# A change to a kernel

A Trainium2 kernel in Tile. Each change is traced through the code before it is run; then its result is given, and at the end why.

## The inputs

From the reference program:

~~~python
D_MODEL = 1024
BATCH = 1
SEQ = 1024
DEPTH = 2
N_META = 16
D_MIX = 1024
FOURIER_HEADS = 4
FOURIER_HEAD_DIM = 64
D_FOURIER = FOURIER_HEADS * FOURIER_HEAD_DIM
POOL_WINDOWS = (2, 4, 8, 16)
N_POOL_GROUPS = 4
POOL_GROUP_DIM = 64
D_POOL = N_POOL_GROUPS * POOL_GROUP_DIM
MLA_HEADS = 4
QK_NOPE_DIM = 128
QK_ROPE_DIM = 64
V_HEAD_DIM = 128
D_ATTN = MLA_HEADS * V_HEAD_DIM
Q_LORA_RANK = 384
KV_LORA_RANK = 256
ROPE_THETA = 10000.0
QUERY_BLOCK = 128
NORM_EPS = 1e-6
IN_SIZES = (D_FOURIER, D_FOURIER, D_POOL, D_POOL, Q_LORA_RANK, KV_LORA_RANK, QK_ROPE_DIM, D_ATTN)
D_IN = 2 * D_FOURIER + 2 * D_POOL + Q_LORA_RANK + KV_LORA_RANK + QK_ROPE_DIM + D_ATTN
DEPTH_2 = 1
PLE_DIM = 256
N_BRANCHES = 4
BRANCH_WIDTH = D_MODEL // 4
HEAD_DIM = 64
N_HEADS = BRANCH_WIDTH // HEAD_DIM
S5_GROUP_CH = 16
S5_GROUPS = BRANCH_WIDTH // S5_GROUP_CH
S5_STATE = 64
RWKV_DECAY_LORA = 64
RWKV_AAA_LORA = 64
RWKV_GATE_LORA = 128
D_FF = 4 * D_MODEL
QBLOCK = 128
LN_EPS = 1e-5
def setup_inputs(seed=0):
    out = dict(first_inputs(seed))
    for name, value in second_inputs(seed + 1).items():
        if name != "x":
            out[name + "_2"] = value
    return out
def setup_inputs(seed=0):
    import zlib
    import numpy as np
    out = dict(_drawn_inputs(seed))
    spreads = {}
    factors = {'q_norm_w': 3.501, 'kv_norm_w': 2.747}
    for name, (base, spread) in spreads.items():
        noise = np.random.default_rng([zlib.crc32(name.encode()), seed]).standard_normal(out[name].shape)
        drawn = base * np.exp(spread * noise) if base else spread * noise
        out[name] = __import__('jax').numpy.asarray(drawn.astype(out[name].dtype))
    for name, factor in factors.items():
        out[name] = (out[name] * factor).astype(out[name].dtype)
    return out
~~~

## The kernel

This version passes the check below. Parts that the changes do not touch are left out, as marked.

~~~python
import math
from contextlib import ExitStack, contextmanager
import numpy as np
import concourse.bacc as bacc
import concourse.bass as bass
import concourse.tile as tile
from concourse import bass_utils, mybir
from concourse.masks import make_identity
from concourse._compat import with_exitstack
F32 = mybir.dt.float32
F32R = mybir.dt.float32r
AF = mybir.ActivationFunctionType
ALU = mybir.AluOpType
AX = mybir.AxisListType
PSUM = bass.MemoryType.PSUM
DRAM = bass.MemoryType.DRAM
P = 128
NM = 16
L1 = 1040
LP = 1044
CH = 348
W = 1048
NCHUNK = [(0, 348), (348, 348), (696, 348)]
TCHUNK = [(0, 512), (512, 512)]
# ... lines 25 to 30 left out
NSLOT = 29
NTEMP = 11
NWEIGHT = 6
NLOAD = 2
class Core:
    def __init__(self, ctx, tc):
        self.tc = tc
# ... lines 38 to 43 stand in the diff
        nc = self.nc
        self.ident = self.cp.tile([P, P], F32, name="ident")
        make_identity(nc, self.ident)
        self.ones = self.cp.tile([P, P], F32, name="ones")
        nc.vector.memset(self.ones, 1.0)
        self.eps = {}
        for v in (1e-6, 1e-5, 64e-5, 0.0):
            self.eps[v] = self.cp.tile([P, 1], F32, name=self.nm("eps"))
            nc.vector.memset(self.eps[v], v)
    @contextmanager
    def phase(self, name):
        old = self.cp
# ... lines 56 to 66 stand in the diff
    def slot(self, s, dt=F32):
        return self.pool.tile([P, W], dt, tag="s", name=self.nm(s), bufs=NSLOT)
    def temp(self, s, dt=F32):
        return self.pool.tile([P, W], dt, tag="t", name=self.nm(s), bufs=NTEMP)
# ... lines 71 to 79 stand in the diff
        return t
    def feed(self, us):
        self.debt += us
        while self.filler is not None and self.debt > 0:
            t = next(self.filler, None)
            if t is None:
                self.filler = None
# ... lines 87 to 97 left out
        lo = new(s + "l", F32R)
        self.split(hi[:, :n], lo[:, :n], src[:, :n])
        return hi, lo
    def weight(self, s, ap):
        part, k, m = ap.shape
        n = k * m
        new = lambda x, dt: self.pool.tile([P, 1040], dt, tag="w", name=self.nm(x), bufs=NWEIGHT)
        raw, hi, lo = new(s, F32), new(s + "h", F32R), new(s + "l", F32R)
        self.nc.sync.dma_start(out=raw[:part, :n].rearrange("p (k m) -> p k m", k=k), in_=ap)
        self.split(hi[:part, :n], lo[:part, :n], raw[:part, :n])
        return (
            hi[:part, :n].rearrange("p (k m) -> p k m", k=k),
            lo[:part, :n].rearrange("p (k m) -> p k m", k=k),
        )
    def mm3(self, out, a, b, start, stop):
        mm = self.nc.tensor.matmul
# ... lines 114 to 135 stand in the diff
                for o, (lo, n) in zip(out, chunks):
                    t = slice(off + lo, off + lo + n)
                    self.mm3(o, (wh[:, k, :], wl[:, k, :]), (xh[:, t], xl[:, t]), k == 0, k == len(x) - 1)
        if before is not None:
            before()
        for out, evac in zip(outs, evacs):
            for c, (lo, n) in enumerate(chunks):
                evac(c, lo, n, out[c])
    def squares(self, tiles, n, off=0):
# ... lines 145 to 154 left out
    def inv_root(self, dst, acc, n, d, eps, floor=None, heads=None):
# ... lines 156 to 159 left out
        r = self.cp.tile([P, 2 * 9], F32, tag="ir", name=self.nm("ir"), bufs=2)
        ps = self.bank("ms")
# ... lines 162 to 164 left out
        nc.scalar.activation(r[:m, : nt * e], ps[:m, : nt * e], AF.Sqrt, bias=self.eps[eps][:m], scale=1.0 / d)
        if floor is not None:
            nc.vector.tensor_scalar(r[:m, : nt * e], r[:m, : nt * e], floor, None, ALU.max)
        nc.vector.reciprocal(r[:m, : nt * e], r[:m, : nt * e])
        per = 512 // m
        for j0 in range(0, nt, per):
            ps = self.bank("mb")
            k = min(per, nt - j0)
            for j in range(j0, j0 + k):
                o = ps[:, (j - j0) * m : (j - j0 + 1) * m]
                col = r[:m, j * e : (j + 1) * e]
                lhs = col.to_broadcast([m, P]) if e == 1 else col.unsqueeze(2).to_broadcast([m, 2, 64])
                nc.tensor.matmul(o, lhs, self.ident[:m, :m], start=True, stop=True)
            nc.scalar.copy(dst[:, j0 * m : j0 * m + k * m], ps[:, : k * m])
class Fourier:
    def __init__(self, c, a, l):
# ... lines 181 to 185 left out
        self.cw = c.cp.tile([P, 512], F32, name=c.nm("fcw"), tag="fcw")
        for t in range(2):
            ps = c.bank("fw")
# ... lines 189 to 198 left out
    def fold(self, x):
# ... lines 200 to 208 left out
        for i, (src, op) in enumerate(((p_, ALU.add), (m_, ALU.subtract), (p_, ALU.subtract), (m_, ALU.add))):
# ... lines 210 to 214 left out
        self.folds.append(f)
    def finish(self, gate):
        c, nc, a = self.c, self.c.nc, self.a
        y = [c.temp("fy") for t in range(2)]
        for par in range(2):
            z01 = (c.temp("fzh", F32R), c.temp("fzl", F32R))
            z2 = c.temp("fz2", F32R)
            z = [(z01[0][:, :512], z01[1][:, :512]), (z01[0][:, 512:1024], z01[1][:, 512:1024]), (z2[:, :512], z2[:, 512:1024])]
            tabs = []
            for n in range(3):
# ... lines 225 to 233 stand in the diff
                            ps[:87, s * 256 + t * P : s * 256 + (t + 1) * P],
                            self.folds[t][par * 2 + s][:, n * 87 : (n + 1) * 87],
                            self.cw[:, (t * 2 + s) * P : (t * 2 + s + 1) * P],
                            start=True,
                            stop=True,
# ... lines 239 to 246 stand in the diff
                    for n in range(3):
                        c.mm3(
                            pab[s][:, :262],
                            (z[n][0][:87, zs], z[n][1][:87, zs]),
                            (tabs[n][:87, th], tabs[n][:87, tl]),
                            n == 0,
                            n == 2,
                        )
                b = c.cp.tile([P, 262], F32, name=c.nm("fb"), tag="fb", bufs=1)
                nc.scalar.copy(b, pab[1][:, :262])
                pa = pab[0]
# ... lines 258 to 264 left out
        for t in range(2):
            nc.gpsimd.tensor_tensor(gate[t][:, :L1], gate[t][:, :L1], y[t][:, :L1], ALU.mult)
            nc.vector.memset(gate[t][:, L1:LP], 0.0)
def pool_prep(c, t, x, pconst):
    nc = c.nc
    xp, s, s2 = c.temp("pxp"), c.temp("ps"), c.temp("ps2")
    if t == 0:
        pad = 4
        nc.vector.memset(xp[:, 0:pad], 0.0)
        nc.vector.memset(xp[:, pad + L1 : W], 0.0)
        nc.scalar.copy(xp[:, pad : pad + L1], x[:, :L1])
        nc.vector.memset(s[:, 0:1], 0.0)
        nc.vector.tensor_tensor(s[:, 1:W], xp[:, 0 : W - 1], xp[:, 1:W], ALU.add)
        nc.vector.tensor_copy(s2[0:64, pad : pad + L1], s[0:64, pad : pad + L1])
        nc.vector.tensor_tensor(
            s2[64:128, pad : pad + L1], s[64:128, pad - 1 : pad - 1 + L1], s[64:128, pad + 1 : pad + 1 + L1], ALU.add
        )
        off = pad
    else:
        nc.vector.tensor_tensor(s2[:, 1:L1], x[:, 0 : L1 - 1], x[:, 1:L1], ALU.add)
        nc.vector.tensor_copy(s2[:, 0:1], x[:, 0:1])
        nc.vector.tensor_copy(s2[:, L1 : L1 + 1], x[:, L1 - 1 : L1])
        nc.vector.tensor_tensor(xp[:, 2 : L1 + 1], s2[:, 0 : L1 - 1], s2[:, 2 : L1 + 1], ALU.add)
        nc.vector.tensor_copy(xp[:, 0:2], s2[:, 0:2])
        nc.vector.tensor_copy(xp[:, L1 + 1 : L1 + 3], s2[:, L1 - 1 : L1 + 1])
        nc.vector.tensor_tensor(s[:, 4 : L1 + 3], xp[:, 0 : L1 - 1], xp[:, 4 : L1 + 3], ALU.add)
        nc.vector.tensor_copy(s[:, 0:4], xp[:, 0:4])
        nc.vector.tensor_copy(s[:, L1 + 3 : L1 + 7], xp[:, L1 - 1 : L1 + 3])
        s2 = c.temp("ps2")
        nc.vector.tensor_copy(s2[0:64, :L1], s[0:64, 3 : L1 + 3])
        nc.vector.tensor_tensor(s2[64:128, 1:L1], s[64:128, 0 : L1 - 1], s[64:128, 8 : L1 + 7], ALU.add)
# ... lines 296 to 298 left out
    nc.vector.memset(y[:, L1:LP], 0.0)
    nc.vector.scalar_tensor_tensor(
        y[:, 8 : L1 - 8],
        s2[:, off + 8 : off + L1 - 8],
        pconst[:, t * 17 + 16 : t * 17 + 17],
        x[:, 8 : L1 - 8],
# ... lines 305 to 307 left out
    for q, (u, v) in enumerate(((0, 8), (L1 - 8, L1))):
        k = t * 17 + q * 8
        nc.vector.tensor_tensor(y[:, u:v], s2[:, off + u : off + v], pconst[:, k : k + 8], ALU.mult)
        nc.vector.tensor_tensor(y[:, u:v], y[:, u:v], x[:, u:v], ALU.subtract)
    return y
def pool_finish(c, a, l, ys, gate, pscale):
    nc = c.nc
    w = c.weight("pw", a["pool_w"][l])
    for t in range(2):
        x = c.split_new("py", ys[t], LP, c.temp)
        g = gate[t]
        def evac(i, lo, n, ps, g=g, t=t):
# ... lines 320 to 322 left out
        c.proj((w[0][:, t : t + 1, :], w[1][:, t : t + 1, :]), [x], NCHUNK, evac)
# ... lines 324 to 330 left out
class Mla:
    SCALE = (128 + 64) ** -0.5
    def __init__(self, c, a, l, last):
# ... lines 334 to 338 left out
        self.groups = [q[i : i + g] for i in range(0, len(q), g)]
    def normed(self, ts, w, d):
        c, nc = self.c, self.c.nc
        r = c.temp("r")
        c.inv_root(r, c.squares(ts, LP), LP, d, 1e-6)
        for i, t in enumerate(ts):
            nc.vector.scalar_tensor_tensor(t[:, :LP], t[:, :LP], w[:, i : i + 1], r[:, :LP], ALU.mult, ALU.mult)
        return ts
    def prepare_keys(self, ckv, kr, kvw):
        c = self.c
        self.kvn = [c.split_new("kn", t, LP) for t in self.normed(ckv, kvw, 256)]
        tab = (c.load("cos", self.a["rope_cos"]), c.load("sin", self.a["rope_sin"]))
        kro = c.temp("kro")
        rope(c, kro, kr, LP, tab)
        self.kr = c.split_new("kr", kro, LP)
    def prepare_queries(self, cq, qw):
        c = self.c
        self.qn = [c.split_new("qn", t, LP, c.temp) for t in self.normed(cq, qw, 384)]
        self.tab = (c.load("cos", self.a["rope_cos"]), c.load("sin", self.a["rope_sin"]))
    def queries(self):
# ... lines 359 to 361 left out
        def rotary(pr):
# ... lines 363 to 366 left out
            c.proj(wq, self.qn, NCHUNK, evac_qr)
            qro = c.temp("qro")
            rope(c, qro, qr, LP, self.tab)
            for e in range(2):
                q2 = c.slot("q2", F32R)
                me, ot = (slice(0, 64), slice(64, 128)) if e == 0 else (slice(64, 128), slice(0, 64))
                nc.scalar.copy(q2[me, :LP], qro[me, :LP])
                nc.vector.tensor_tensor(q2[ot, :LP], qro[me, :LP], q2[me, :LP].bitcast(F32), ALU.subtract)
                self.qrope[2 * pr + e] = (q2, me)
        def plain(h):
# ... lines 377 to 383 left out
            c.proj(wq, self.qn, NCHUNK, evac_q)
# ... lines 385 to 390 left out
    def values(self, pr, vt):
        c, l = self.c, self.l
        wv = c.weight("wv", self.a["w_v"][l, pr])
        s = [c.slot("v", F32R) for _ in range(5)]
        for kt in range(9):
            ps = c.bank("v")
            ts = slice(kt * KT, (kt + 1) * KT)
            for k in range(2):
                kh, kl = self.kvn[k]
                c.mm3(ps[:KT, :256], (kh[:, ts], kl[:, ts]), (wv[0][:, k, :], wv[1][:, k, :]), k == 0, k == 1)
            if kt < 8:
                o = (kt % 4) * 256
                hi, lo = s[kt // 4][:KT, o : o + 256], s[2 + kt // 4][:KT, o : o + 256]
            else:
                hi, lo = s[4][:KT, 0:256], s[4][:KT, 256:512]
            c.split(hi, lo, ps[:KT, :256])
            vt.append((hi, lo))
            yield
    def keys(self, h, out):
        c = self.c
        wk = c.weight("wk", self.a["w_k"][self.l, h])
        new = c.slot if h % 2 == 0 else c.side
        kh, kl = new("kh", F32R), new("kl", F32R)
        out[h] = (kh, kl)
        for lo, n in NCHUNK:
            t = slice(lo, lo + n)
            ps = c.bank("k")
            for k in range(2):
                xh, xl = self.kvn[k]
                c.mm3(ps[:, :n], (wk[0][:, k, :], wk[1][:, k, :]), (xh[:, t], xl[:, t]), k == 0, k == 1)
            c.split(kh[:, t], kl[:, t], ps[:, :n])
            yield
    def scores(self, h, k, q0, n, tiles):
# ... lines 424 to 450 stand in the diff
        c, nc = self.c, self.c.nc
        gn = sum(n for _, n in grp)
        g0 = grp[0][0]
        kb = 512 // gn
        per = W // gn // kb * kb
        pts = {}
# ... lines 457 to 463 stand in the diff
        po = None
        def transposes(b):
            kts = list(range(b * kb, min(9, (b + 1) * kb)))
            if kts[0] % per == 0:
                pts["hl"] = (c.temp("pth", F32R), c.temp("ptl", F32R))
            hi, lo = pts["hl"]
            pt = c.bank("pt")
            x = 0
            for kt in kts:
                for (q0, n), (p, mx) in zip(grp, tiles):
                    nc.tensor.transpose(pt[:KT, x : x + n], p[:n, kt * KT : (kt + 1) * KT], c.ident[:n, :n])
# ... lines 475 to 477 left out
            for j, kt in enumerate(kts):
# ... lines 479 to 486 left out
        for b in range(nb + d):
            if b < nb:
                transposes(b)
            if b >= d:
                if po is None:
                    po = c.bank("po")
# ... lines 493 to 495 left out
            yield
    def attend(self, gate, late):
        ks, vts = {}, {0: [], 1: []}
        self.queries()
        for _ in self.keys(0, ks):
            pass
        for _ in self.values(0, vts[0]):
            pass
        lag = 3
        work, waiting = [], []
        slot = 0
        credit = 0.0
# ... lines 508 to 518 stand in the diff
                nb = -(-9 // (512 // sum(n for _, n in grp)))
                rate = (nb + 3) / (3 * len(grp))
                for q0, n in grp:
                    for _ in self.scores(h, ks[h], q0, n, tiles):
                        slot += 1
                        while waiting and waiting[0][0] <= slot:
                            work.append(waiting.pop(0)[1])
                        credit = min(credit + rate, 3.0) if work else 0.0
                        while work and credit >= 1.0:
                            if next(work[0], 0) == 0:
# ... lines 529 to 535 stand in the diff
                for s in side:
                    for _ in s:
                        pass
        for g in work + [w for _, w in waiting]:
            for _ in g:
                pass
def first_half(c, a, vec, pconst):
# ... lines 543 to 545 left out
    for l in range(2):
        last = l == 1
        nw = vec[:, l * 8 : l * 8 + 8]
        v0 = 24 + l * 7
        qw, kvw, pscale = vec[:, v0 : v0 + 3], vec[:, v0 + 3 : v0 + 5], vec[:, v0 + 5 : v0 + 7]
        hx = []
        acc = None
        def normed_part(t, k, w, n, hx):
# ... lines 554 to 559 left out
            hx.append((hi, lo))
# ... lines 561 to 569 left out
        ws = []
        if l == 0:
            for k in range(8):
                t = c.slot("h")
                nc.sync.dma_start(out=t[:, :LP], in_=src[k])
                if k in (0, 2):
                    ws.append(c.weight("wi", a["w_in"][l, 7 + k // 2]))
                normed_part(t, k, nw, LP, hx)
            del t
        else:
            hx = h_new
            acc = h_acc
            ws = [c.weight("wi", a["w_in"][l, 7 + f]) for f in range(2)]
        r = c.cp.tile([P, LP], F32, name=c.nm("r"), tag="r", bufs=1)
        def project(f, silu=False, w=None):
# ... lines 585 to 590 left out
            if w in ws:
                return t, evac
            c.proj(w, hx, NCHUNK, evac)
            return t
        at = Mla(c, a, l, last)
        mspill = c.dr.tile([4, P, LP], F32, name=f"mspill{l}")
        first = [project(7 + f, w=ws[f]) for f in range(2)]
        c.proj_side_by_side(
            ws, hx, NCHUNK, [e for _, e in first], before=lambda: c.inv_root(r, acc, LP, 1024, 1e-6)
        )
        ckv = [t for t, _ in first]
        del first, ws
        ws = []
# ... lines 604 to 610 left out
        py = [pool_prep(c, t, project(2 + t), pconst) for t in range(2)]
        fo.finish(fg)
        for k in range(2):
            nc.sync.dma_start(out=mspill[k], in_=fg[k][:, :LP])
        pg = [project(12 + f, True) for f in range(2)]
        pool_finish(c, a, l, py, pg, pscale)
        for k in range(2):
            nc.sync.dma_start(out=mspill[2 + k], in_=pg[k][:, :LP])
# ... lines 619 to 624 left out
        lo0, n0, chunks = (0, LP, NCHUNK) if not last else (NM, 1024, TCHUNK)
        mx = [None] * 8
        def split_mix(k, t):
            hi, lo = c.slot("mh", F32R), c.slot("ml", F32R)
            c.split(hi[:, lo0 : lo0 + n0], lo[:, lo0 : lo0 + n0], t[:, lo0 : lo0 + n0])
            mx[k] = (hi, lo)
        def late(gi):
            for k in range(7):
                if k // 3 == gi:
                    split_mix(k, c.load("mx", mspill[k]) if k < 4 else gate[k - 4])
                    yield
# ... lines 636 to 640 left out
        nxt = vec[:, 8:16]
        spill = c.dr.tile([8, P, LP], F32, name=f"spill{l}") if not last else None
        for f in range(8):
# ... lines 644 to 648 left out
            c.proj(w, mx, chunks, evac, off=lo0)
            if last:
                h_new.append(n_)
                square(n_, n0)
            else:
                nc.sync.dma_start(out=spill[f], in_=n_[:, :LP])
                normed_part(n_, f, nxt, LP, h_new)
        del mx, gate
# ... lines 657 to 660 left out
    fw = vec[:, 16:24]
# ... lines 662 to 665 left out
def attn_consts(c, a):
    t = c.cp.tile([P, 896], F32R, name="attn_const")
# ... lines 668 to 675 left out
class Heads:
    def __init__(self, c, project, wv, h, fox, consts, f_bias=None):
# ... lines 678 to 681 left out
        ws = [c.weight(name + "v", wv[i][:, :, :nv]) for i in range(2)]
        self.v = []
        ff = c.cp.tile([P, 32], F32, name=c.nm("ff"), tag="ff", bufs=1) if fox else None
        for kt in range(8):
            if kt % 4 == 0:
                hi, lo = c.slot("vh", F32R), c.slot("vl", F32R)
            ps = c.bank("v")
            ts = slice(kt * P, (kt + 1) * P)
            for k in range(8):
                w = [x[:, k % 4, :] for x in ws[k // 4]]
# ... lines 692 to 696 left out
            self.v.append((hi[:, o], lo[:, o]))
# ... lines 698 to 700 left out
    def pair(self, p):
        c, nc = self.c, self.c.nc
        half = (slice(0, 64), slice(64, 128))
        qs = [c.slot("qa", F32R) for _ in range(2)]
        ks = [c.slot("ka", F32R) for _ in range(2)]
# ... lines 706 to 714 left out
        def evac_k(i, lo, n, ps):
            t = slice(lo, lo + n)
            for e in range(2):
                me, ot = half[e], half[1 - e]
                nc.scalar.copy(ks[e][me, t], ps[me])
                nc.scalar.copy(ks[e][ot, t], ps[me])
                nc.vector.tensor_tensor(kl[me, t], ps[me], ks[e][me, t].bitcast(F32), ALU.subtract)
# ... lines 722 to 724 left out
        return [((qs[e], half[e]), (ks[e], kl)) for e in range(2)]
    def forget(self, ff, bias):
        c, nc = self.c, self.c.nc
        x, e, u, l = c.temp("fx"), c.temp("fe"), c.temp("fu"), c.temp("fl")
        for i in range(2):
            ps = c.bank("ft")
            for j in range(4):
                kt = 4 * i + j
                nc.tensor.transpose(ps[:4, j * P : (j + 1) * P], ff[:, kt * 4 : kt * 4 + 4], c.ident)
            nc.scalar.activation(x[:4, i * 512 : (i + 1) * 512], ps[:4, :], AF.Identity, bias=bias)
# ... lines 735 to 737 left out
        nc.scalar.activation(e, e, AF.Exp, scale=-1.0)
# ... lines 739 to 743 left out
        nc.vector.tensor_tensor_scan(e, self.k["ones"][:4, 0:1].to_broadcast([4, n]), x, 0.0, ALU.mult, ALU.add)
# ... lines 745 to 749 left out
    def scores(self, qk, h, i):
# ... lines 751 to 754 left out
        parts = []
        for lo in range(0, n, 512):
            m = min(512, n - lo)
            ks = slice(lo, lo + m)
            o = c.bank("sc")[:, :m]
            nc.tensor.matmul(o, qa[:, qs], ka[:, ks], start=True, stop=False)
# ... lines 761 to 763 left out
            if self.fox:
                nc.tensor.matmul(o, self.k["sel"][:, h * P : (h + 1) * P], self.c2[:, ks], start=False, stop=False)
            nc.tensor.matmul(o, qa[me, qs], kl[me, ks], start=False, stop=True)
            parts.append((lo, m, o))
        return parts, n
    def weights(self, qk, h, i):
        c, nc = self.c, self.c.nc
        parts, n = self.scores(qk, h, i)
        p = c.temp("p")
        if self.fox:
            mx = c.cp.tile([P, 6], F32, name=c.nm("mx"), tag="mx", bufs=8)
            for x, (lo, m, ps) in enumerate(parts):
                nc.vector.tensor_reduce(mx[:, x : x + 1], ps, AX.X, ALU.max, negate=True)
            if len(parts) == 2:
                nc.vector.tensor_tensor(mx[:, 0:1], mx[:, 0:1], mx[:, 1:2], ALU.min)
            for x, (lo, m, ps) in enumerate(parts):
                nc.scalar.activation(
                    p[:, lo : lo + m], ps, AF.Exp, bias=mx[:, 0:1], accum_out=mx[:, 2 + x : 3 + x]
                )
            if len(parts) == 2:
                nc.vector.tensor_tensor(mx[:, 2:3], mx[:, 2:3], mx[:, 3:4], ALU.add)
            nc.vector.reciprocal(mx[:, 4:5], mx[:, 2:3])
            nc.vector.tensor_scalar(p[:, :n], p[:, :n], mx[:, 4:5], None, ALU.mult)
        else:
            r = c.temp("rest")
            for lo, m, ps in parts:
# ... lines 790 to 792 left out
            nc.vector.tensor_tensor_scan(
                r[:, n:0:-1], r[:, n:0:-1], self.k["ones"][:, 0:1].to_broadcast([P, n]), 1.0, ALU.mult, ALU.mult
# ... lines 795 to 797 left out
    def output(self, h, tiles, ptiles, y):
# ... lines 799 to 801 left out
        po = c.bank("po")
        pts = {}
        def transposes(b):
# ... lines 805 to 807 left out
            pt = c.bank("pt")
            x = 0
            o = (b % 2) * 512
            for kt in range(2 * b, min(nk, 2 * b + 2)):
                x0 = x
                for i, p in zip(tiles, ptiles):
                    if kt <= i:
                        nc.tensor.transpose(pt[:, x : x + P], p[:, kt * P : (kt + 1) * P], c.ident)
# ... lines 816 to 828 left out
        for b in range(nb + d):
# ... lines 830 to 833 left out
            yield
        nc.scalar.copy(y[h // 2][(h % 2) * 64 : (h % 2) * 64 + 64, g0 * P : g0 * P + gn], po[:64, :gn])
        yield
    def attend(self, y):
        pending, left = None, 0
        for h in range(4):
            if h % 2 == 0:
                qk = self.pair(h // 2)
            for tiles in ((6, 7), (4, 5), (2, 3), (0, 1)):
                ptiles = []
                for j, i in enumerate(tiles):
                    ptiles.append(self.weights(qk[h % 2], h, i))
                    if pending is not None:
                        share = -(-left // (len(tiles) - j))
                        for _ in range(share):
# ... lines 849 to 852 left out
        for _ in pending:
            pass
def rwkv_consts(c, a):
# ... lines 856 to 859 left out
    k = {n: t[:, i * P : (i + 1) * P] for i, n in enumerate(names)}
    k.update(bd64=k["bdmask"], eye16=t[:, 640:896])
    return k
class Rwkv:
    DEC = math.exp(-0.5)
    def __init__(self, c, a, project, vec, consts):
        self.c, self.a, self.project, self.vec, self.k = c, a, project, vec, consts
        nc = c.nc
        self.wa2 = c.cp.tile([P, 512], F32, name="wa2")
# ... lines 869 to 873 left out
    def shifted(self, f, j, new):
# ... lines 875 to 881 left out
        nc.vector.scalar_tensor_tensor(
            x[:, :1024], d[:, :1024], self.vec["mu"][:, j : j + 1], t[:, 1:1025], ALU.mult, ALU.add
        )
        return x
    def headsum(self, src, evac):
        c, nc = self.c, self.c.nc
        for lo in (0, 512):
            ps = c.bank("hs")
            nc.tensor.matmul(ps, self.k["bd64"], src[:, lo : lo + 512], start=True, stop=True)
            evac(slice(lo, lo + 512), ps)
    def prepare(self, p):
        c, nc, vec = self.c, self.c.nc, self.vec
        col = lambda n: vec[n][:, p : p + 1]
# ... lines 895 to 897 left out
        for lo in (0, 512):
            t = slice(lo, lo + 512)
            ps = c.bank("lw")
            nc.tensor.matmul(ps, self.wa2[0:64, p * P : p * P + P], self.wa[0:64, t], start=True, stop=True)
            nc.scalar.activation(cs[:, t], ps, AF.Sigmoid, bias=col("w0"))
            ps = c.bank("la")
            nc.tensor.matmul(ps, self.wa2[64:128, p * P : p * P + P], self.wa[64:128, t], start=True, stop=True)
            nc.scalar.activation(al[:, t], ps, AF.Sigmoid, bias=col("a0"))
# ... lines 906 to 911 left out
        nc.scalar.activation(e1[:, 1:1025], cs[:, T], AF.Exp, scale=-self.DEC)
        nc.scalar.activation(e2[:, T], cs[:, T], AF.Exp, scale=self.DEC)
        self.lam = c.cp.tile([P, 16], F32, name=c.nm("lam"), tag="lam", bufs=2)
# ... lines 915 to 920 left out
        nc.vector.reciprocal(rn[:, T], rn[:, T])
# ... lines 922 to 934 left out
        ar = [c.slot("ar") for _ in range(2)]
# ... lines 936 to 946 left out
    def block_inverse(self, ut):
# ... lines 948 to 960 left out
        for i in range(14, -1, -1):
            n = 15 - i
            t = tmp[:, : n * n].rearrange("p (j c) -> p j c", j=n)
            nc.vector.tensor_tensor(
                t, u[:, i, i + 1 : 16].unsqueeze(2).to_broadcast([64, n, n]), x[:, i + 1 : 16, i + 1 : 16], ALU.mult
            )
            nc.vector.tensor_reduce(x[:, i, i + 1 : 16], t.rearrange("p j c -> p c j"), AX.X, ALU.add)
# ... lines 968 to 977 left out
    def half(self, p, i, z, y):
# ... lines 979 to 985 left out
        for rows, uo, ro in ((bt, ut, mr), (kt, ku, kr)):
            for b2 in range(2):
                ps = [c.bank("m"), c.bank("m")]
# ... lines 989 to 997 left out
                for e in range(2):
                    v = ps[e].rearrange("p (b j t) -> p b j t", b=2, j=2)
                    for j, (o, mk) in enumerate(((uo, "m_strict"), (ro, "m_incl"))):
                        nc.vector.tensor_tensor(
                            m4(o, P)[:, 2 * b2 : 2 * b2 + 2, e, :],
                            v[:, :, j, :],
                            K[mk].unsqueeze(1).to_broadcast([P, 2, P]),
# ... lines 1005 to 1008 left out
        lam = self.lam[:, 8 * i : 8 * i + 8].unsqueeze(2).to_broadcast([P, 8, 64])
# ... lines 1010 to 1028 left out
        ps = c.bank("kv")
# ... lines 1030 to 1049 left out
        add = lambda x: lambda t, ps: nc.vector.tensor_tensor(x[:, t], ps, x[:, t], ALU.add)
# ... lines 1051 to 1054 left out
        x2 = c.temp("x2")
# ... lines 1056 to 1064 left out
        pr, py = c.bank("pr"), c.bank("py")
# ... lines 1066 to 1090 left out
        py = c.bank("py")
# ... lines 1092 to 1121 left out
    def norm(self, p, y):
        c, nc, vec = self.c, self.c.nc, self.vec
# ... lines 1124 to 1134 left out
        for lo in (0, 512):
# ... lines 1136 to 1152 left out
class S5:
# ... lines 1154 to 1163 left out
    def parameters(self):
# ... lines 1165 to 1211 left out
        f = lambda x: x.unsqueeze(2).to_broadcast([P, 8, 32])
# ... lines 1213 to 1219 left out
        self.bz = [c.slot("s5z") for _ in range(2)]
        ps = c.bank("s5t")
        for x in range(4):
            nc.tensor.transpose(ps[:, x * P : (x + 1) * P], bb[:, x * P : (x + 1) * P], c.ident)
# ... lines 1224 to 1235 left out
        C, S, M, X = tv(cosT), tv(sinT), tv(magT), tv(tm)
# ... lines 1237 to 1239 left out
        while n < T:
            b = lambda x: x[:, :, n - 1 : n].to_broadcast([P, 8, n])
            lo, hi, th = slice(0, n), slice(n, 2 * n), slice(0, n)
            TT(C[:, :, hi], C[:, :, lo], b(C), ALU.mult)
            TT(X[:, :, th], S[:, :, lo], b(S), ALU.mult)
            TT(C[:, :, hi], C[:, :, hi], X[:, :, th], ALU.subtract)
            TT(S[:, :, hi], S[:, :, lo], b(C), ALU.mult)
            TT(X[:, :, th], C[:, :, lo], b(S), ALU.mult)
            TT(S[:, :, hi], S[:, :, hi], X[:, :, th], ALU.add)
            n *= 2
        v.tensor_copy(M, mag.unsqueeze(2).to_broadcast([P, 8, T]))
        v.memset(M[:, :, 0], 0.0)
        self.C, self.S, self.M, self.mag = cosT, sinT, magT, mag
    def run(self, y, dcol):
# ... lines 1254 to 1257 left out
        for k in range(1024 // T):
            for s in range(2):
                tok = slice(k * T, (k + 1) * T)
                half = slice(s * 512, s * 512 + 512)
                C, S = self.C[:, half], self.S[:, half]
                bu = [c.bank("bu") for _ in range(2)]
# ... lines 1264 to 1293 left out
                if k + 1 < 1024 // T:
                    nc_ = c.cp.tile([P, 8], F32, name=c.nm("scar"), tag="scar", bufs=4)
# ... lines 1296 to 1299 left out
                ps = c.bank("sy")
# ... lines 1301 to 1314 left out
    def gate(self, y, bcol):
# ... lines 1316 to 1319 left out
        for s in range(2):
            w = c.weight("glu", self.a["s5_glu"][s])
            sg = c.temp("sg")
            def evac(i, lo, n, ps):
                t = slice(lo, lo + n)
                nc.scalar.activation(sg[:, t], ps, AF.Sigmoid, bias=bcol[:, s : s + 1])
            c.proj(w, yx, TCHUNK, evac)
            nc.vector.tensor_tensor(y[s][:, :1024], y[s][:, :1024], sg[:, :1024], ALU.mult)
def second_half(c, a, x2, vec2, out):
    nc = c.nc
    T = slice(0, 1024)
    hx = [c.split_new("x", x2[k], 1024) for k in range(8)]
    del x2[:]
# ... lines 1333 to 1344 left out
    with c.phase("rwkv"):
        Rwkv(c, a, project, vec2, rwkv_consts(c, a)).run(keep(2))
    with c.phase("s5"):
        y = [c.slot("ys") for _ in range(2)]
        s5 = S5(c, a, project, None)
        s5.run(y, vec2["s5_d"])
        s5.gate(y, vec2["s5_b"])
# ... lines 1352 to 1354 left out
    for i, n in enumerate(SPILLED):
# ... lines 1356 to 1358 left out
    with c.phase("heads"):
        k = attn_consts(c, a)
        for n, fox in ((1, True), (3, False)):
            y = [c.slot("yh") for _ in range(2)]
            Heads(c, project, a["w_fv" if fox else "w_sv"], hx, fox, k, vec2["fox"]).attend(y)
# ... lines 1364 to 1367 left out
    for n in (0, 2, 1, 3):
        yx = []
        for p in range(2):
            t = c.load("yb", yd[n, p])
            yx.append(c.split_new("yb", t, 1024))
# ... lines 1373 to 1384 left out
    mx = []
    for k in range(8):
        mx.append(c.split_new("mg", merged[k], 1024, c.slot if k < 6 else c.temp))
# ... lines 1388 to 1396 left out
    for f in range(8):
        t = c.temp("r1")
        c.proj(c.weight("wo2", a["w_out_2"][f]), mx, TCHUNK, lambda i, lo, m, ps: residual(f, t, lo, m, ps, None))
        hs.append(t)
    del mx
    layer_norm(c, hs, vec2["ln1_g"], vec2["ln1_b"])
    hx = []
    for f in range(8):
        hx.append(c.split_new("h1", hs[f], 1024))
    del hs
    px = []
    for k in range(2):
        t = c.load("p", a["p"][k])
        px.append(c.split_new("p", t, 1024))
    acc = []
    for f in range(8):
# ... lines 1413 to 1425 left out
        acc.append(t)
    del px
    f0 = 0
    for size in MLP_CHUNKS:
        gx = []
        for f in range(f0, f0 + size):
# ... lines 1432 to 1440 left out
            gx.append((hi, lo_))
# ... lines 1442 to 1449 left out
    layer_norm(c, acc, vec2["ln2_g"], vec2["ln2_b"])
    for f in range(8):
        nc.sync.dma_start(out=out[f], in_=acc[f][:, T])
def layer_norm(c, ts, g, b):
    nc = c.nc
    for lo in (0, 512):
        t = slice(lo, lo + 512)
        ps = c.bank("lm")
        for f in range(8):
            nc.tensor.matmul(ps, c.ones, ts[f][:, t], start=(f == 0), stop=(f == 7))
        pv = c.bank("lv")
# ... lines 1461 to 1466 left out
        nc.scalar.activation(r[:, :512], pv, AF.Sqrt, bias=c.eps[1e-5], scale=1.0 / 1024)
        nc.vector.reciprocal(r[:, :512], r[:, :512])
        for f in range(8):
            nc.vector.scalar_tensor_tensor(ts[f][:, t], ts[f][:, t], g[:, f : f + 1], r[:, :512], ALU.mult, ALU.mult)
            nc.scalar.activation(ts[f][:, t], ts[f][:, t], AF.Identity, bias=b[:, f : f + 1])
def _cols(v):
    return np.ascontiguousarray(np.asarray(v).reshape(-1, P).T)
def _wtiles(w, groups):
    w = np.asarray(w)
    k = w.shape[0] // P
    out = []
    for g in groups:
        out.append(w[:, g].reshape(k, P, len(g)).transpose(1, 0, 2))
# ... lines 1480 to 1492 left out
def first_constants():
# ... lines 1494 to 1496 left out
    for par in range(2):
        ls = np.arange(261) * 2 if par == 0 else np.arange(260) * 2 + 1
        ang = 2 * np.pi * ((k[:, None] * ls[None, :]) % L1) / L1
        tab[par * 2, :, : len(ls)] = np.cos(ang)
        s = np.sin(ang)
        s[(2 * k[:, None] * ls[None, :]) % L1 == 0] = 0.0
        tab[par * 2 + 1, :, : len(ls)] = s
    hi, lo = _round12(tab)
# ... lines 1505 to 1507 left out
    sc = 1.0 / math.sqrt(64 * L1)
    cs = np.zeros((P, 256))
    for e in range(2):
        o = slice(e * 64, e * 64 + 64)
        cs[o, e * 64 : e * 64 + 64] = np.cos(ang) * sc
        cs[o, 128 + e * 64 : 128 + e * 64 + 64] = np.sin(ang) * sc
    inv = np.float32(1.0) / (10000.0 ** (np.arange(0, 64, 2) / 64)).astype(np.float32)
    pos = np.arange(LP, dtype=np.float32)
# ... lines 1516 to 1521 left out
    idx = np.arange(L1)
    for t in range(2):
        for e in range(2):
            w = (2, 4, 8, 16)[2 * t + e]
            cnt = np.clip(idx + w // 2, 0, L1) - np.clip(idx - w // 2, 0, L1)
# ... lines 1527 to 1539 left out
):
    x = np.asarray(x)
    xt = np.zeros((1024, LP), x.dtype)
    xt[:, :NM] = np.asarray(meta_tokens).T
    xt[:, NM:L1] = x[0].T
# ... lines 1545 to 1547 left out
    cols.append(np.concatenate([krc, krc]))
    cols += [ar(i, i + P) for i in (256, 384, 768, 896, 1728, 1856, 1984, 2112)]
    qc = [ar(h * 192, h * 192 + 128) for h in range(4)]
    for p in range(2):
        qc.append(np.concatenate([(2 * p + e) * 192 + 128 + ROPE_PERM for e in range(2)]))
# ... lines 1553 to 1556 left out
    vec = [_cols(np.asarray(norm_w)[0]), _cols(np.asarray(norm_w)[1]), _cols(final_norm_w)]
    for l in range(2):
        vec += [_cols(np.asarray(q_norm_w)[l]), _cols(np.asarray(kv_norm_w)[l]), _cols(np.asarray(pool_scale)[l])]
    return {
        "x": xt.reshape(8, P, LP),
        "vec": np.ascontiguousarray(np.concatenate(vec, 1)),
# ... lines 1563 to 1571 left out
def second_constants():
    i = np.arange(P)
    fox = np.where(i[None, :] <= i[:, None], 0.0, -1e30)
    sb = np.where(i[None, :] < i[:, None], 0.0, -1e30)
# ... lines 1576 to 1580 left out
    same = lambda n: s // n == t // n
# ... lines 1582 to 1595 left out
def _s5_layout(lam_re, lam_im, log_dt, b_re, b_im, c_re, c_im, glu_w):
# ... lines 1597 to 1600 left out
    for e in range(2):
        o = slice(64 * e, 64 * e + 64)
        for i, b in enumerate((b_re, b_im)):
            bc[i, o, :, e, :] = b[e::2].transpose(1, 0, 2)
        for i, m in enumerate((c_re, c_im)):
# ... lines 1606 to 1629 left out
def second_layout(w):
# ... lines 1631 to 1636 left out
    bias = np.zeros((P, 1), w["fox_f_bias"].dtype)
    bias[:4, 0] = w["fox_f_bias"]
    lora = np.concatenate([np.concatenate([w["rwkv_w2"], w["rwkv_a2"]]), w["rwkv_g2"]], 1)
    return {
# ... lines 1641 to 1644 left out
        "vec2": np.ascontiguousarray(np.concatenate([_cols(w[n]) for _, n in VEC2] + [bias], 1)),
# ... lines 1646 to 1655 left out
def load_vec2(c, ap):
    t = c.cp.tile([P, sum(VEC2_COLS) + 1], F32, name="vec2")
    c.nc.sync.dma_start(out=t, in_=ap)
    vec, x = {}, 0
    for (n, _), w in zip(VEC2, VEC2_COLS):
        vec[n] = t[:, x : x + w]
        x += w
    vec["fox"] = t[:4, x : x + 1]
    return vec
IN_NAMES = (
    "x vec w_in fourier_w pool_w w_q w_k w_v w_out fourier_tab fourier_cs rope_cos rope_sin pool_const "
    "w_in_2 w_fv w_sv rwkv_lora vec2 w_branch w_out_2 ple_gate ple_w p mlp_w1 mlp_w2 s5_par s5_bc s5_glu "
# ... lines 1668 to 1670 left out
def tile_network(ctx: ExitStack, tc: tile.TileContext, *aps):
    a, out = dict(zip(IN_NAMES, aps)), aps[-1]
    c = Core(ctx, tc)
    nc = c.nc
    vec2 = load_vec2(c, a["vec2"])
    with c.phase("mixing"):
        vec = c.cp.tile([P, 38], F32, name="vec")
# ... lines 1678 to 1687 stand in the diff
    host = {**first_layout(**first), **second_layout(second)}
    nc = bacc.Bacc("TRN2", target_bir_lowering=False, num_devices=1)
    arrays, args = {}, []
    for name in IN_NAMES:
        v = np.ascontiguousarray(host[name])
        arrays[f"in_{name}_dram"] = v
        args.append(nc.dram_tensor(f"in_{name}_dram", v.shape, mybir.dt.from_np(v.dtype), kind="ExternalInput").ap())
    args.append(nc.dram_tensor("out_0_dram", (8, P, 1024), F32, kind="ExternalOutput").ap())
# ... lines 1696 to 1700 left out
~~~

## The check

Each version is built for the chip and then run in the instruction-level simulator with its race detector on. The run must end, and the outputs must be finite and agree with the reference within bounds. A version can fail by a data race, a semaphore race, a deadlock, NaN or inf, wrong values, a read of memory that it has not written, or a refusal by the build. The simulator fills memory that was never written with NaN and refuses most reads of bytes that still belong to an earlier tile. Tile gives a tile its slot at its first write; tiles of one tag take their slots in the order in which the code first writes them, while other ready work may be reordered; a deadlock over slots is found when the kernel is built. The race detector takes semaphore waits and drains, with what follows from them, as order. Queue order serves between TensorE's matmuls and transposes, except in the row-tile case below; on another engine it does not order a compute instruction's write after an earlier compute instruction's read, whatever the distance. It also counts as data races, when nothing orders them, two engines on one PSUM bank and 32-partition quadrant, reads included; two matmuls from different row tiles of one tiling mode into one bank and quadrant; and two Pool instructions in which different Q7 cores both read or both write the same 16 partitions, the cores being counted from each operand's start partition. A wait on an engine's compute instruction covers its earlier compute instructions. Most reads of SBUF or PSUM bytes last written under another tensor's name are refused, padding included.

## Change 1, to the kernel above

~~~diff
--- before.py
+++ after.py
@@ -38,6 +38,7 @@
         self.nc = tc.nc
         self.pool = ctx.enter_context(tc.tile_pool(name="slots", bufs=NSLOT))
         self.cp = ctx.enter_context(tc.tile_pool(name="consts", bufs=1))
+        self.psum = ctx.enter_context(tc.tile_pool(name="banks", bufs=8, space=PSUM))
         self.dr = ctx.enter_context(tc.tile_pool(name="spill", bufs=1, space=DRAM))
         self.n = 0
         self.filler, self.debt = None, 0.0
@@ -56,11 +57,6 @@
         with self.tc.tile_pool(name=name, bufs=1) as self.cp:
             yield
         self.cp = old
-    @contextmanager
-    def banks(self, wide, single):
-        with self.tc.tile_pool(name=f"pw{self.n}", bufs=1, space=PSUM) as self.psum:
-            self.wide, self.single = wide, single
-            yield
     def nm(self, s):
         self.n += 1
         return f"{s}_{self.n}"
@@ -71,9 +67,7 @@
     def side(self, s, dt=F32):
         return self.pool.tile([P, W], dt, tag="l", name=self.nm(s), bufs=NLOAD)
     def bank(self, s):
-        return self.psum.tile([P, 512], F32, tag="b", name=self.nm(s), bufs=self.single)
-    def bank3(self, s):
-        return self.psum.tile([P, 3, 512], F32, tag="b3", name=self.nm(s), bufs=self.wide)
+        return self.psum.tile([P, 512], F32, tag="b", name=self.nm(s), bufs=8)
     def load(self, s, ap):
         t = self.side(s)
         self.nc.sync.dma_start(out=t[:, : ap.shape[-1]], in_=ap)
@@ -114,22 +108,16 @@
         mm(out, a[0], b[0], start=start, stop=False)
         mm(out, a[0], b[1], start=False, stop=False)
         mm(out, a[1], b[0], start=False, stop=stop)
-    def outputs(self, m, chunks):
-        if len(chunks) == 3:
-            t = self.bank3("pj")
-            return [t[:m, c, :n] for c, (_, n) in enumerate(chunks)]
-        return [self.bank("pj")[:m, :n] for _, n in chunks]
     def proj(self, w, x, chunks, evac, off=0):
         wh, wl = w
-        out = self.outputs(wh.shape[2], chunks) if len(chunks) == 3 else None
         for c, (lo, n) in enumerate(chunks):
-            o = out[c] if out else self.bank("pj")[: wh.shape[2], :n]
+            o = self.bank("pj")[: wh.shape[2], :n]
             t = slice(off + lo, off + lo + n)
             for k, (xh, xl) in enumerate(x):
                 self.mm3(o, (wh[:, k, :], wl[:, k, :]), (xh[:, t], xl[:, t]), k == 0, k == len(x) - 1)
             evac(c, lo, n, o)
     def proj_side_by_side(self, ws, x, chunks, evacs, off=0, before=None):
-        outs = [self.outputs(w[0].shape[2], chunks) for w in ws]
+        outs = [[self.bank("pj")[: w[0].shape[2], :n] for _, n in chunks] for w in ws]
         for k in range(len(x)):
             xh, xl = x[k]
             for (wh, wl), out in zip(ws, outs):
@@ -225,9 +213,8 @@
                 tb = c.temp("ftb", F32R)
                 nc.gpsimd.dma_start(out=tb[:87, :1048], in_=a["fourier_tab"][par, n])
                 tabs.append(tb)
-            fz = c.bank3("fz")
             for n in range(3):
-                ps = fz[:, n, :]
+                ps = c.bank("fz")
                 for s in range(2):
                     for t in range(2):
                         nc.tensor.matmul(
@@ -239,8 +226,7 @@
                         )
                 c.split(z[n][0][:87], z[n][1][:87], ps[:87])
             for t in range(2):
-                fab = c.bank3("fab")
-                pab = [fab[:, 0, :], fab[:, 1, :]]
+                pab = [c.bank("fab"), c.bank("fab")]
                 for s in range(2):
                     zs = slice(s * 256 + t * P, s * 256 + (t + 1) * P)
                     th, tl = slice(s * 262, (s + 1) * 262), slice(524 + s * 262, 524 + (s + 1) * 262)
@@ -424,27 +410,25 @@
         c, nc = self.c, self.c.nc
         (qh, ql), (kh, kl), (krh, krl), (q2, me) = self.q[h], k, self.kr, self.qrope[h]
         qs = slice(q0, q0 + n)
-        sc = c.bank3("sc")
-        nc.vector.memset(sc[:n, 2, L1 - 696 : CH], -1e30)
-        for ci, (lo, m) in enumerate(NCHUNK):
+        mx = c.cp.tile([P, 8], F32, name=c.nm("mx"), tag="mx", bufs=12)
+        parts = []
+        for x, (lo, m) in enumerate(NCHUNK):
             m = min(m, L1 - lo)
             ks = slice(lo, lo + m)
-            o = sc[:n, ci, :m]
+            o = c.bank("sc")[:n, :m]
             c.mm3(o, (qh[:, qs], ql[:, qs]), (kh[:, ks], kl[:, ks]), True, False)
             nc.tensor.matmul(o, q2[:, qs], krh[:, ks], start=False, stop=False)
             nc.tensor.matmul(o, q2[me, qs], krl[me, ks], start=False, stop=True)
-            if ci == 2:
-                mx = c.cp.tile([P, 3], F32, name=c.nm("mx"), tag="mx", bufs=12)
-                nc.vector.tensor_reduce(mx[:n, 0:1], sc[:n, :, :CH], AX.XY, ALU.max, negate=True)
+            nc.vector.tensor_reduce(mx[:n, x : x + 1], o, AX.X, ALU.max)
+            parts.append((ks, o))
+            if x == 2:
+                nc.vector.tensor_reduce(mx[:n, 3:4], mx[:n, 0:3], AX.X, ALU.max, negate=True)
                 p = c.temp("p")
-                nc.scalar.activation(
-                    p[:n, :LP].rearrange("p (c n) -> p c n", c=3),
-                    sc[:n, :, :CH],
-                    AF.Exp,
-                    bias=mx[:n, 0:1],
-                    accum_out=mx[:n, 1:2],
-                )
-                nc.vector.reciprocal(mx[:n, 2:3], mx[:n, 1:2])
+                nc.vector.memset(p[:n, L1:LP], 0.0)
+                for x, (ks, o) in enumerate(parts):
+                    nc.scalar.activation(p[:n, ks], o, AF.Exp, bias=mx[:n, 3:4], accum_out=mx[:n, 4 + x : 5 + x])
+                nc.vector.tensor_reduce(mx[:n, 7:8], mx[:n, 4:7], AX.X, ALU.add)
+                nc.vector.reciprocal(mx[:n, 7:8], mx[:n, 7:8])
                 tiles.append((p, mx))
             yield
     def output(self, h, vt, grp, tiles, gate):
@@ -457,7 +441,7 @@
         ps = c.bank("rb")
         x = 0
         for (_, n), (p, mx) in zip(grp, tiles):
-            nc.tensor.matmul(ps[:, x : x + n], mx[:n, 2:3].to_broadcast([n, P]), c.ident[:n, :n], start=True, stop=True)
+            nc.tensor.matmul(ps[:, x : x + n], mx[:n, 7:8].to_broadcast([n, P]), c.ident[:n, :n], start=True, stop=True)
             x += n
         nc.vector.tensor_tensor(gate[:, g0 : g0 + gn], ps[:, :gn], gate[:, g0 : g0 + gn], ALU.mult)
         yield
@@ -508,11 +492,10 @@
         for h in range(4):
             for gi, grp in enumerate(self.groups):
                 side = []
-                if gi == len(self.groups) - 1:
-                    if h < 3:
-                        side.append(self.keys(h + 1, ks))
-                    if h == 1:
-                        side.append(self.values(1, vts[1]))
+                if gi == len(self.groups) - 1 and h < 3:
+                    side.append(self.keys(h + 1, ks))
+                if (h, gi) == (2, 0):
+                    side.append(self.values(1, vts[1]))
                 if h == 3:
                     side.append(late(gi))
                 tiles = []
@@ -529,7 +512,7 @@
                                 work.pop(0)
                                 continue
                             credit -= 1.0
-                        for _ in range(2 if h == 1 and gi == len(self.groups) - 1 else 1):
+                        for _ in range(2 if (h, gi) == (2, 0) else 1):
                             if side and next(side[0], 0) == 0:
                                 side.pop(0)
                 waiting.append((slot + lag, self.output(h, vts[h // 2], grp, tiles, gate[h])))
@@ -1678,10 +1661,8 @@
         nc.sync.dma_start(out=vec, in_=a["vec"])
         pconst = c.cp.tile([P, 34], F32, name="pconst")
         nc.sync.dma_start(out=pconst, in_=a["pool_const"])
-        with c.banks(2, 2):
-            x2 = first_half(c, a, vec, pconst)
-    with c.banks(0, 8):
-        second_half(c, a, x2, vec2, out)
+        x2 = first_half(c, a, vec, pconst)
+    second_half(c, a, x2, vec2, out)
 def kernel(**inputs):
     first = {k: v for k, v in inputs.items() if not k.endswith("_2")}
     second = {k[:-2]: v for k, v in inputs.items() if k.endswith("_2")}
~~~

### Trace

1. The hunks, in order.
   - Core: a PSUM pool "banks" with bufs=8 is opened in `__init__`. `banks` and `bank3` go; `bank` gives [P, 512] F32 under tag "b" with bufs=8.
   - `proj` and `proj_side_by_side`: one "pj" bank per chunk; `outputs` goes.
   - Fourier: "fz" becomes one bank per n, and "fab" two banks.
   - `Mla.scores`: three "sc" banks instead of one three-bank tile, `mx` [P, 8] instead of [P, 3], per-chunk max and Exp, a memset of p's padding, and no PSUM memset.
   - `Mla.output`: the reciprocal is read from column 7.
   - `attend`: `values(1)` moves from the last group of h = 1 to (h, gi) = (2, 0).
   - Tail: the two `with c.banks` blocks go.

2. PSUM size. One tile is 512 × 4 = 2048 B, which is one bank, and eight of them make 16 KiB. The Trainium skill's PSUM page gives 8 banks of 2 KiB per partition. Before, 2 × 3 + 2 = 8 banks. No other PSUM pool is printed, so the space fits exactly.

3. `proj`. Chunk c writes `o = self.bank("pj")[: wh.shape[2], :n]` with n = 348 or 512, so at most 2048 B. Its k loop starts with k == 0 and stops at the last k, and `evac(c, lo, n, o)` follows. The evac callbacks still get an [m, n] operand. One open bank per chunk closes it.

4. `proj_side_by_side`. Two weights by three chunks give six open banks. `before()` then runs `inv_root`, before any evac. Can two remaining banks serve it? It takes "ms", read by the Sqrt into `r`, then "mb" in turns, each drained by `nc.scalar.copy(dst[...], ps[...])`. None of those readers needs a pj bank to be freed. Two banks suffice, so no cycle over slots arises. The accumulation groups sit in six separate banks, so no start flag clears another group's bits.

5. Fourier. For n = 0, 1, 2 the bank is filled by four 128-column products, each with start and stop, at columns 0, 128, 256 and 384. Then `c.split(z[n][0][:87], z[n][1][:87], ps[:87])` reads all 512 columns; each z slice is 512 wide. The start flag clears bits of the whole bank but no data, and nothing accumulates afterwards. `pab` has two separate banks as it had before; `b` copies `pab[1][:, :262]` and `pa` stays in the other. Lines 258 to 264 are left out and read `pa`, whose shape on the free axis is still sufficient at 512.

6. `scores`, by hand. x = 0: lo 0, m 348; x = 1: lo 348, m 348; x = 2: lo 696, m = min(348, 1040 − 696) = 344. Each chunk's five matmuls open with start=True and close with `stop=True`. The reduce writes `mx[:n, x : x + 1]`. At x = 2, columns 0 to 2 are all written, and the negated maximum goes to column 3. The Exp loop writes sums to columns 4, 5, 6; the add reads 4:7 into 7, and the reciprocal works in place on 7. Every column is written before its read.

7. Does the inner `for x, (ks, o) in enumerate(parts)` break the outer loop? It reuses x, ks and o, but it runs only in the last outer trip and leaves x = 2. `parts` holds its own three pairs. After it come only writes to fixed columns, `tiles.append` and `yield`. Harmless.

8. Padding of p. The transposes read `p[:n, kt * KT : (kt + 1) * KT]` for nine kt, up to column LP = 1044, since 9 × 116 covers LP (the value of KT is left out). The Exps write 0 to 1040. `nc.vector.memset(p[:n, L1:LP], 0.0)` writes 1040 to 1044 under the same tile. The old code got zero there from Exp of −1e30, so the values agree. The row sum now excludes only terms that were zero.

9. Engines and ordering there. VectorE takes one PSUM input, ScalarE reads PSUM and writes SBUF, and both are legal. The reduce and the Exp of one bank are on different engines, but the Exp takes `bias=mx[:n, 3:4]`, which derives from all three reduces. While the PE fills bank x + 1, VectorE reads bank x, a different bank. The Trainium skill's PSUM page makes a collision a matter of bank and quadrant, so separate banks are clear. The `q2[me, ...]` 64-row matmul uses the same `me` throughout one head's bank, so no second row tile of its tiling mode meets it in the bank before a reader has drained it.

10. Slots of tag "b" during attention. Held at once: up to 3 sc until the Exps, 1 po over an output's span, and one of rb, pt, k or v at a time. That is about 5 or 6 of 8. A sc bank also waits for p's temp, and p is asked for at the same program point as before, with NTEMP = 11 and the same output interleaving, so earlier p tiles are freed by work that does not need these sc banks. The Heads, Rwkv and S5 parts had 8 single banks already and keep 8.

11. `mx` slots. The first write is now at x = 0, earlier than before. With 12 buffers and groups of about three query blocks, two or three groups in flight hold at most 9. Its bytes grow from 12 to 32 per slot, and padding to 32 B per partition leaves the footprint unchanged, so no space sum moves.

12. Moved `values(1)`. Who reads vts[1]? `self.output(h, vts[h // 2], ...)` with h = 2 and h = 3. For (2, 0), the generator is queued in `waiting` and its body runs only by `next`. It has lag 3, and the drain `for s in side: for _ in s: pass` directly follows the append, before any further slot is counted. All nine entries are appended by then. `late(gi)` uses indices k // 3 up to 2, pointing to at least three groups, so (2, 0) is not the last group and `keys(3)` comes later.

13. Tag "s" for the move. At (2, 0) the visible holders are kvn 4, kr 2, q and q2 of heads 2 and 3: 6, v of pair 0: 5, k of head 2: 2, and gates presumably 4 (left out). That makes 23; five more give 28 of 29. At the old place, head 1's three q slots were held besides, so pressure falls. kvn is live, because `keys(3)` reads it still later in h = 2. Pair 0's v is freed by pending outputs of h = 1, which do not read pair 1. Weight tag "w" needs 3 of 6, as in the old place. The move holds.

14. Column 7. `mx[:n, 7:8].to_broadcast([n, P])` in `output` matches the reciprocal of step 6. `accum_out` on a fresh column has the same form as the printed fox branch.

15. Weighing. Nothing found fails on a printed line. The riskiest new access is the transposes' read of p's columns 1040 to 1044, closed by the added `memset(p[:n, L1:LP], 0.0)`. The next is six pj banks open while `inv_root` runs, closed by the two free banks that its sequential readers release. The elided lines leave a small residue of doubt. The forecast is that it passes.

Verdict before the run: it passes the check (chance of passing: 88 in 100).

### Result

The version passed the check.

## Why change 1 passed

A near version deadlocked:

~~~text
DeadlockException: Deadlock detected!
Tile v_516_3496 (needed by I-3571, InstTensorTensor from kernel.py::88) is waiting for a slot of tag 's' of pool 'slots' (bufs=29); all of that tag's slots are held by kh_501_3424, kl_502_3425, knh_76_494, knh_78_498, knl_77_495, knl_79_499, krh_84_512, krl_85_513, q2_276_2198, q2_302_2335, q2_303_2338, qh_288_2251, qh_307_2347, qh_315_2391, ql_289_2252, ql_308_2348, ql_316_2392, u_241_1803, u_248_1891, u_255_1979, u_262_2067, v_331_2470, v_332_2471, v_333_2472, v_334_2473, v_335_2474, v_513_3493, v_514_3494, v_515_3495.
[cut]
~~~

From that version to this one:

~~~diff
--- before.py
+++ after.py
@@ -493,9 +493,8 @@
             for gi, grp in enumerate(self.groups):
                 side = []
-                if gi == len(self.groups) - 1:
-                    if h < 3:
-                        side.append(self.keys(h + 1, ks))
-                    if h == 1:
-                        side.append(self.values(1, vts[1]))
+                if gi == len(self.groups) - 1 and h < 3:
+                    side.append(self.keys(h + 1, ks))
+                if (h, gi) == (2, 0):
+                    side.append(self.values(1, vts[1]))
                 if h == 3:
                     side.append(late(gi))
@@ -514,5 +513,5 @@
                                 continue
                             credit -= 1.0
-                        for _ in range(2 if h == 1 and gi == len(self.groups) - 1 else 1):
+                        for _ in range(2 if (h, gi) == (2, 0) else 1):
                             if side and next(side[0], 0) == 0:
                                 side.pop(0)
~~~

The deciding place is tag "s" (`NSLOT = 29`) while `values(1, vts[1])` takes its five `v` slots. The line that keeps it right is `if (h, gi) == (2, 0):`.

The near version made those tiles in the last group of h = 1. Its message lists 29 holders: k 2, kn 4, kr 2, q2 3, qh and ql 6, u 4, v 8. `v_516_3496`, the fourth of pair 1's five, gets no slot, and a fifth would follow, so 31 are wanted. Three holders, likely `q2_276_2198`, `qh_288_2251` and `ql_289_2252`, are head 1's queries, still read by the rest of that head's scores. At (2, 0) head 1's scores are all traced before pair 1's tiles, so those three can be freed without them: 31 − 3 = 28 of 29.

The kernel before the change had the old place and passed. There `sc` came from `bank3`, a tag apart from `v`'s banks. With one tag "b", v banks that cannot be evacuated likely stand before the later `sc` banks, so head 1's scores cannot end. The cut message does not show that link.

The deciding rule, that tiles of one tag get slots in the order of their first writes, comes from the check; the full tag comes from the message.

On a chip. No chip run of this version is shown, and a pass in the simulator leaves that open.

The trace in hindsight. The forecast was right, and step 13 decided it: "That makes 23; five more give 28 of 29", with head 1's three query slots held besides at the old place. The near run's list confirms both counts: 31 there, 28 here. The four gates that step 13 presumed from left-out lines are likely the four `u` tiles. The final step named p's padding as the riskiest access, while the near run shows the slot count to be the tight one. The pass also settles the six open pj banks of step 4.

To carry over. When PSUM tags are merged or a generator that allocates tiles is moved, count the holders of each slot tag at the moment of its first writes, and check that the readers which free them do not queue behind the blocked tile.
